# A change to a kernel

A Trainium2 kernel in raw Bass. Each change is traced through the code before it is run; then its result is given, and at the end why.

## The inputs

From the reference program:

~~~python
D_MODEL = 1024
BATCH = 1
SEQ = 256
DEPTH = 2
PLE_DIM = 256
MLA_HEADS = 8
MLA_NOPE = 64
MLA_ROPE = 32
MLA_V = 64
MLA_QK = MLA_NOPE + MLA_ROPE
MLA_Q_LORA = 384
MLA_KV_LORA = 128
ROPE_THETA = 10000.0
Q_BLOCK = 128
FNET_GROUPS = 4
GQA_Q_HEADS = 8
GQA_KV_HEADS = 2
GQA_GROUP = GQA_Q_HEADS // GQA_KV_HEADS
GQA_HEAD_DIM = 64
WINDOW = 128
WIN_BLOCK = 128
FFN_DIM = -(-8 * D_MODEL // (3 * 256)) * 256
RMS_EPS = 1e-6
IN_SPLITS = (MLA_Q_LORA, MLA_KV_LORA, MLA_ROPE,
             GQA_Q_HEADS * GQA_HEAD_DIM, GQA_KV_HEADS * GQA_HEAD_DIM, GQA_KV_HEADS * GQA_HEAD_DIM,
             D_MODEL, D_MODEL, D_MODEL)
IN_COLS = sum(IN_SPLITS)
N_HEADS = 16
HEAD_DIM = 64
ATTN_DIM = N_HEADS * HEAD_DIM
ROT_DIM = HEAD_DIM // 4
ROPE_THETA_2 = 500000.0
D_FF = 2816
FFN_RESIDUAL_WEIGHT = 0.5
N_A_LAYERS = DEPTH // 2
N_B_LAYERS = DEPTH - N_A_LAYERS
DILATION_PAIRS = ((128, 1), (512, 4), (2048, 16))
MOBA_BLOCK = 256
MOBA_TOPK = 3
MOBA_Q_CHUNK = 32
def setup_inputs(seed=0):
    out = dict(first_inputs(seed))
    for name, value in second_inputs(seed + 1).items():
        if name != "x":
            out[name + "_2"] = value
    return out
def setup_inputs(seed=0):
    import zlib
    import numpy as np
    out = dict(_drawn_inputs(seed))
    spreads = {}
    factors = {'mla_q_norm': 3.635,
     'gqa_sink': 5.743,
     'ffn1_norm_2': 8.0,
     'mix_norm_2': 8.0,
     'ffn2_norm_2': 8.0,
     'kv_norm_2': 8.0,
     'final_norm_2': 2.727}
    for name, (base, spread) in spreads.items():
        noise = np.random.default_rng([zlib.crc32(name.encode()), seed]).standard_normal(out[name].shape)
        drawn = base * np.exp(spread * noise) if base else spread * noise
        out[name] = __import__('jax').numpy.asarray(drawn.astype(out[name].dtype))
    for name, factor in factors.items():
        out[name] = (out[name] * factor).astype(out[name].dtype)
    return out
~~~

## The kernel

This version passes the check below. Parts that the changes do not touch are left out, as marked.

~~~python
import math
from contextlib import ExitStack
import numpy as np
import concourse.bass as bass
from concourse import mybir
P = 128
S = 256
T = S // P
D = 1024
DT = D // P
DEPTH = 2
PLE = 256
# ... lines 13 to 27 left out
FFN = 2816
CH = 256
NCH = FFN // CH
H2, HD2, ROT = 16, 64, 16
# ... lines 32 to 47 left out
UNITS_FFN = 3 * NCH
SPIN = "va"
def runs(*parts):
    return "".join(k * n for k, n in parts)
HALF1 = runs(("v", 6), ("a", 4), ("a", 2), ("v", 12), ("a", 4), ("v", 4), ("a", 2), ("v", 2),
# ... lines 53 to 59 stand in the diff
    0, 4, 6, 8, 10, 14, 18, 34, 36, 40, 44, 66)
TURN_FFN2 = ("v", 4 + 2 * NCH)
TURN2 = runs(TURN_FFN2, ("v", 4), ("a", 4), ("v", 4), ("a", 16), TURN_FFN2, ("v", 4),
             TURN_FFN2, ("v", 4), ("v", 4), ("a", 4), ("a", 16), TURN_FFN2)
SCORE1 = runs(("a", H1), ("v", H1))
SCORE2 = runs(("v", 2 * H2))
CLASSES = {
    "half": (HALF1, HALF2),
    "turn": (TURN1, TURN2),
    "score": (SCORE1, SCORE2),
    "gu": ("v" * (2 * NCH), "v" * (2 * NCH * 4)),
    "pair": ("v" * H1, "v" * H2),
# ... lines 72 to 74 left out
AHEAD_ONE, AHEAD_TWO = 6, 3
BASE = 1
BY_DMA = ("landed", "gain_in", "aux_in")
PER_LAYER = dict(
    landed=32 * UNITS1 // SLOTS, hi=UNITS1, lo=UNITS1,
    half_done=len(HALF1), turn_done=len(TURN1), score_done=2 * H1, gu_done=2 * NCH, pair_done=H1,
    half_hi=3 * FGROUPS, turn_hi=TURN1.count("v") - 6, pair_hi=H1,
    squared=14, inverse=14, gain_in=48, aux_in=32, silu=2 * NCH,
    h_ready=6, c_ready=2, x_ready=6, e_ready=2, merged=2,
    q_ready=1, k_ready=1, kc_ready=1, shift=2 * H1, expd=H1, probs=2 * H1, alibi=H1,
# ... lines 85 to 89 left out
PER_CHUNK = dict(landed=32, hi=3, lo=3, used=2, gu_done=2, gu_read_v=2, turn_done=2, turn_hi=2,
                 turn_read_v=2, silu=2)
def unit_ends():
# ... lines 93 to 98 left out
    def wide(units, hf):
        return [*plain(units - 1), ("half_done", hf + 2)]
    def ffn(gu, hf):
        out = [*plain(1), ("gu_done", gu + 2)]
        for c in range(1, NCH):
            out += [*plain(1), ("gu_done", gu + 2 * c + 2), *plain(1)]
        return [*out, ("half_done", hf + 2)]
# ... lines 106 to 112 left out
    for units, hf in ((4, HF_GA), (2, HF_BA), (4, HF_GC), (2, HF_BC),
                      (4, HF_OUT), (1, HF_PROJ)):
        one += wide(units, hf)
    one += ffn(0, HF_DOWN) + wide(4, HF_PG)
    assert len(one) == UNITS1
    per_layer, used = used, 0
# ... lines 119 to 126 stand in the diff
    def __init__(self):
        self.layer = None
        self.chunk = None
    def at(self, name, n):
# ... lines 131 to 142 left out
    def read(self, cls, k):
        one, two = CLASSES[cls]
        if self.layer is None and k >= 0:
            return two[k], f"{cls}_read_{two[k]}", two[: k + 1].count(two[k])
# ... lines 147 to 157 left out
def two_blocks(nc, A, out):
    ctx = ExitStack()
    with ctx:
# ... lines 161 to 170 left out
        act_hi = sb("act_hi", [P, DT, S], F32R)
        act_lo = sb("act_lo", [P, DT, S], F32R)
# ... lines 173 to 218 left out
        with block2:
            def b2(name, shape, dt=F32):
                return block2.enter_context(nc.sbuf_tensor(name, shape, dt))
            q2 = b2("q2", [P, T, D])
            k2 = b2("k2", [P, T, D])
            v2 = b2("v2", [P, T, D])
            qT2 = b2("qT2", [P, H2 // 2, S])
            kT2 = b2("kT2", [P, H2 // 2, S])
            o2_hi = b2("o2_hi", [P, DT, S], F32R)
            o2_lo = b2("o2_lo", [P, DT, S], F32R)
# ... lines 229 to 260 left out
        def _(sp):
            w = Place()
            def load(u, parts):
                sp.wait_ge(sem("lo"), w.at("lo", u - SLOTS + 1))
                assert len(parts) == 2
                for dst, src in parts:
                    sp.dma_start(dst, src).then_inc(landed[u % SLOTS], 16)
# ... lines 268 to 270 left out
            def wide(u, name, li, k0, n0=0):
                v = u_view(raw, u, 2, D)
                load(u, [(v[:, k:k + 1, :], block(name, li, k0 + k, 1, n0, D)) for k in range(2)])
            def ffn_units(u, names, li):
# ... lines 275 to 294 left out
                with sp.Fori(0, NCH - 3) as i:
# ... lines 296 to 301 left out
                gu(last, 0, (NCH - 1) * CH)
                gu(last + 1, 4, (NCH - 1) * CH)
                down(last + 2, (NCH - 2) * CH)
                down(last + 3, (NCH - 1) * CH)
            sp.dma_start(xs[:, :, :], A["x"][0, :, :].rearrange("(t p) n -> p t n", p=P)).then_inc(s_in["x"], 16)
            with sp.Fori(0, DEPTH) as li:
# ... lines 308 to 328 left out
                for u0, g0, br, name, tiles in ((U_GATE_A, 0, U_BR_A, "w_branch_a", 4),
                                                (U_GATE_C, 2, U_BR_C, "w_branch_c", 4)):
                    for j in range(4):
                        wide(u0 + j, "w_in", li, 2 * j, Z_SMALL + g0 * D)
                    for j in range(tiles // 2):
                        wide(br + j, name, li, 2 * j)
                for j in range(4):
                    wide(U_OUT + j, "w_out", li, 2 * j)
                wide(U_PROJ, "w_ple_proj", li, 0)
                ffn_units(U_FFN, ("w_ffn_gate", "w_ffn_up", "w_ffn_down"), li)
                for j in range(4):
                    wide(U_PGATE + j, "w_ple_gate", li, 2 * j)
# ... lines 341 to 346 left out
            for n in range(3):
                for j in range(4):
                    wide(u + j, "a_w_qkv_2", 0, 2 * j, n * D)
                u += 4
            for j in range(4):
                wide(u + j, "a_w_o_2", 0, 2 * j)
# ... lines 353 to 370 stand in the diff
                sp.dma_start(out[0, t * P:(t + 1) * P, :], ht[:, t, :]).then_inc(s_in["out"], 16)
            sp.wait_ge(s_in["out"], 16 * T)
        @blk.tensor
        def _(pe):
# ... lines 375 to 378 left out
            def was_read(cls, k):
                _, name, n = w.read(cls, k)
                pe.wait_ge(sem(name), w.at(name, n))
            def unit_there(u):
                pe.wait_ge(sem("lo"), w.at("lo", u + 1))
            def product(outs, hi, lo, whs, wls, start, stop):
                for o, a in zip(outs, whs):
                    nc.tensor.matmul(o, hi, a, start=start, stop=False)
                for o, a in zip(outs, wls):
                    nc.tensor.matmul(o, hi, a, start=False, stop=False)
                for o, a in zip(outs, whs):
                    last = nc.tensor.matmul(o, lo, a, start=False, stop=stop)
                return last
            def turn(k, src, n, rows=P, dst=None):
                free_before("turn", k)
# ... lines 394 to 397 left out
            def stay_warm(k, n):
                free_before("turn", k)
                for _ in range(n):
                    nc.tensor.transpose(ps[:, 2 + k % 2, 0:P], ident[:, :], ident[:, :])
            def rows(k, name, n, src=None, ahead=AHEAD_TWO):
                src = ht if src is None else src
                turned = [False, False]
                def turn_tile(t):
                    if not turned[t]:
                        turned[t] = True
                        pe.wait_ge(sem(name), w.at(name, n + t + 1))
                        for g in range(2):
                            turn(k + 2 * t + g, lambda j: src[:, t, (4 * g + j) * P:(4 * g + j + 1) * P], 4)
                def ready(t, kt):
                    if kt in (0, ahead):
                        turn_tile(0 if (t, kt) == (0, 0) else 1)
                    if kt % 4 == 0:
                        was_read("turn", k + 2 * t + kt // 4)
                return ready, turn_tile
            def wide_job(u, units, hf, hi, lo, ready=None, late=None):
                for j0 in range(0, units, 2):
                    for t in range(T):
                        for j in range(j0, min(j0 + 2, units)):
# ... lines 421 to 424 left out
                            if late and (j, t) == (units - 1, T - 1):
                                late()
                            vh, vl = u_view(whi, u + j, 2, D), u_view(wlo, u + j, 2, D)
                            for k in range(2):
# ... lines 429 to 432 left out
                                last = product(outs, hi[:, kt, t * P:(t + 1) * P], lo[:, kt, t * P:(t + 1) * P],
# ... lines 434 to 440 left out
            def ffn(u, gu, tn, hf, ready):
                def gate_up(u, gu, ready=None):
                    def tile(t):
                        free_before("gu", gu + t)
                        for j in range(2):
# ... lines 446 to 448 left out
                            for k in range(4):
# ... lines 450 to 452 left out
                                last = product([ps[:, t, :]], act_hi[:, kt, t * P:(t + 1) * P],
                                               act_lo[:, kt, t * P:(t + 1) * P],
# ... lines 455 to 459 left out
                def turn_hidden(n, tn, tiles=range(T)):
                    for t in tiles:
                        pe.wait_ge(sem("gu_read_v"), w.at("gu_read_v", n + t + 1))
                        turn(tn + t, lambda j: hid[:, t, j * P:(j + 1) * P], CH // P)
                def down(u, tn, tiles=range(T), start=False, stop=False):
                    unit_there(u)
                    vh, vl = u_view(whi, u, 2, D), u_view(wlo, u, 2, D)
                    for t in tiles:
                        if start:
                            free_before("half", hf + t)
                        was_read("turn", tn + t)
# ... lines 471 to 490 left out
                with pe.Fori(0, NCH - 3) as i:
# ... lines 492 to 494 left out
                u, gu, tn = u + UNITS_FFN - 4, gu + 2 * (NCH - 1), tn + 2 * (NCH - 1)
# ... lines 496 to 498 left out
                down(u + 2, tn - T, tiles=(0,))
                turn_hidden(gu, tn, tiles=(0,))
# ... lines 501 to 504 left out
            def head(i, sc, tn, q, k, v, causal):
# ... lines 506 to 513 left out
                def turn_probs():
                    free_before("turn", tn)
                    pe.wait_ge(sem("probs"), w.at("probs", sc + 1))
# ... lines 517 to 534 left out
            def attend(heads, scored, values):
                n = len(heads)
                for s in range(n):
                    for i in (s, s + 1) if s == 0 else (s + 1,):
                        if scored <= i < n:
                            heads[i][0]()
                    if s == 2:
                        was_read("half", values)
                    if s >= 2:
                        heads[s - 2][2]()
                    if s >= 1:
                        heads[s - 1][1]()
# ... lines 547 to 561 left out
            def layer1():
# ... lines 563 to 642 left out
                pe.wait_ge(sem("q_ready"), w.at("q_ready", 1))
# ... lines 644 to 648 left out
                for t in range(T):
                    for g in range(2):
                        turn(TN_K + 2 * t + g, lambda j: kfull[:, t, 4 * g + j, :], 4, QK)
                for k in (TN_QC + 1, TN_KC + 1, TN_Q + 3, TN_K + 3):
                    was_read("turn", k)
# ... lines 654 to 663 left out
                def half_job(i, hi, lo, tiles=range(T)):
# ... lines 665 to 667 left out
                    for t in tiles:
# ... lines 669 to 671 left out
                        for k in range(4):
                            last = product([ps[:, 4 + 2 * t, :]], hi[:, 4 * j + k, t * P:(t + 1) * P],
                                           lo[:, 4 * j + k, t * P:(t + 1) * P],
# ... lines 675 to 682 left out
                others += [lambda i=i: half_job(i, act_hi, act_lo) for i in range(4)]
                branch = [lambda i=i: half_job(i, four_hi, four_lo) for i in range(4, 7)]
                branch += [lambda t=t: half_job(7, four_hi, four_lo, (t,)) for t in range(T)]
                def first_branch():
                    was_read("half", HF_F + 3 * FGROUPS - 1)
# ... lines 688 to 690 left out
                def after_heads(t, kt):
                    if (t, kt) == (0, 1):
                        heads[-1][2]()
                    if kt == 0:
                        was_read("pair", H1 - T + t)
                wide_job(U_GATE_A, 4, HF_GA, act_hi, act_lo, after_heads)
                wide_job(U_BR_A, 2, HF_BA, co_hi, co_lo)
                wide_job(U_GATE_C, 4, HF_GC, act_hi, act_lo)
                pe.wait_ge(sem("aux_in"), w.at("aux_in", 32))
                for t in range(T):
                    turn(TN_P + t, lambda j: probT[:, 0, t, j * P:(j + 1) * P], PLE // P)
                merged, turn_merged = rows(TN_MERGE, "h_ready", 2)
                wide_job(U_BR_C, 2, HF_BC, oc_hi, oc_lo, late=lambda: turn_merged(0))
                wide_job(U_OUT, 4, HF_OUT, act_hi, act_lo, merged)
                for t in range(T):
                    was_read("turn", TN_P + t)
                wide_job(U_PROJ, 1, HF_PROJ, hid_hi, hid_lo)
                ffn(U_FFN, 0, TN_HID, HF_DOWN, rows(TN_FFN, "h_ready", 4, ahead=AHEAD_ONE)[0])
                stay_warm(TN_PLE, WARM_SHORT)
                wide_job(U_PGATE, 4, HF_PG, act_hi, act_lo, rows(TN_PLE, "x_ready", 2, xs)[0])
# ... lines 711 to 719 left out
            def h_rows(ahead=AHEAD_TWO):
                nonlocal tn, hr
                hr += 2
                tn += 4
                return rows(tn - 4, "h_ready", hr - 2, ahead=ahead)[0]
            def ffn_here():
                nonlocal u, gu, tn, hf
                ready = h_rows(AHEAD_ONE)
                ffn(u, gu, tn, hf, ready)
                u, gu, tn, hf = u + UNITS_FFN, gu + 2 * NCH, tn + 2 * NCH, hf + 2
                if tn < len(TURN2):
                    stay_warm(tn, WARM_SHORT)
            def wide_here(hi, lo, ready=None):
                nonlocal u, hf
                wide_job(u, 4, hf, hi, lo, ready)
                u, hf = u + 4, hf + 2
            def head_turner(name, n, src):
# ... lines 737 to 739 left out
                def turn_heads(e):
# ... lines 741 to 743 left out
                    turn(base + e, lambda j: src[:, t, (4 * g + j) * P:(4 * g + j + 1) * P], 4)
                return turn_heads, base + 3
            def beside(steps, ready=None):
                def call(t, kt):
                    if ready is not None:
                        ready(t, kt)
                    if (t, kt) in steps:
                        steps[t, kt]()
                return call
            def heads_here(sc):
                nonlocal tn
                heads = []
                for i in range(H2):
                    part = slice(HD2 * (i % 2), HD2 * (i % 2 + 1))
                    heads.append(head(i, sc + i, tn + i, halves2(qT2[part, i // 2, :]), kT2[part, i // 2, :],
                                      v2[:, :, i * HD2:(i + 1) * HD2], True))
                tn += H2
                return heads
            def output_job(heads, pair):
# ... lines 763 to 765 left out
                wide_here(o2_hi, o2_lo, beside({
                    (0, 0): lambda: was_read("pair", pair - 1), (0, 1): last_turn, (0, 2): heads[-1][2],
                    (1, 0): lambda: was_read("pair", pair)}))
            ffn_here()
            wide_here(act_hi, act_lo, h_rows())
            turn_q, last_q = head_turner("q_ready", 1, q2)
            wide_here(act_hi, act_lo, beside({(0, 4 + e): lambda e=e: turn_q(e) for e in range(4)}))
            turn_k, last_k = head_turner("k_ready", 1, k2)
            heads = heads_here(0)
            def first_score():
                for k in (last_q - 1, last_q, last_k - 1, last_k):
                    was_read("turn", k)
                heads[0][0]()
            steps = {(0, 4 + e): lambda e=e: turn_k(e) for e in range(4)}
            steps.update({(1, 5): first_score, (1, 6): heads[1][0]})
            wide_here(act_hi, act_lo, beside(steps))
# ... lines 782 to 801 stand in the diff
            return n % PER_LAYER["squared"] if w.layer is not None else n
        def soft_of(i):
            return [soft[:, n, i % 4, :] for n in range(5)]
        @blk.scalar
        def _(act):
            w = Place()
            done = [0]
            def split(n):
                for _ in range(n):
                    u = done[0]
                    if w.layer is None and u == len(ENDS2):
                        return
                    act.wait_ge(landed[u % SLOTS], w.at(f"landed{u % SLOTS}", 32 * (u // SLOTS + 1)))
                    if not at_start:
                        name, k = w.end_of(u - SLOTS)
                        act.wait_ge(sem(name), w.at(name, k))
                    words = unit_words(u) if w.layer is not None else UW
                    nc.scalar.activation(whi[:, u % SLOTS, 0:words], raw[:, u % SLOTS, 0:words], ACT.Copy)\
                        .then_inc(sem("hi"), 1)
                    done[0] += 1
            def turned_hi(k, dst, n=4):
                act.wait_ge(sem("turn_done"), w.at("turn_done", k + 1))
                nc.scalar.activation(dst, ps[:, 2 + k % 2, 0:n * P].rearrange("p (j c) -> p j c", j=n),
                                     ACT.Copy).then_inc(sem("turn_hi"), 1)
            def turned_copy(k, dst, n=4, rows=P):
# ... lines 827 to 836 stand in the diff
                return ps[:, 4 + 2 * (hf % 2):4 + 2 * (hf % 2) + banks, :].rearrange("p b n -> p (b n)")
            def square(n, src):
                words = src.shape[-1]
                act.wait_ge(sem("squared"), w.at("squared", n))
                nc.scalar.activation(junk[:, 0:words], src, ACT.Square, scale=float(words) ** -0.5,
                                     accum_out=stat[:, stat_of(w, n), 0:1])\
                    .then_inc(sem("squared"), 1)
            def ffn(gu, tn, silu_n):
                def silu(gu, t, tn=None):
                    act.wait_ge(sem("gu_done"), w.at("gu_done", gu + t + 1))
                    if tn is not None:
                        act.wait_ge(sem("turn_done"), w.at("turn_done", tn + t + 1))
                    nc.scalar.activation(hid[:, t, :], ps[:, t, 0:CH], ACT.Silu).then_inc(sem("silu"), 1)
                def hidden_hi(tn, tiles=range(T)):
                    for t in tiles:
                        turned_hi(tn + t, hid_hi[:, :, t * P:(t + 1) * P], CH // P)
                def chunk(gu, tn):
                    silu(gu, 0, tn)
                    hidden_hi(tn)
                    split(1)
                    silu(gu, 1, tn)
                    split(2)
                silu(gu, 0)
                split(1)
                silu(gu, 1)
                split(1)
                chunk(gu + 2, tn)
                with act.Fori(0, NCH - 3) as i:
                    w.chunk = i
                    chunk(gu + 4, tn + 2)
                w.chunk = None
                done[0] += 3 * (NCH - 4)
                last = NCH - 1
                gu, tn = gu + 2 * last, tn + 2 * last
                hidden_hi(tn - T)
                silu(gu, 0, tn - T)
                hidden_hi(tn, (0,))
                split(1)
                silu(gu, 1, tn - T)
                split(1)
                hidden_hi(tn, (1,))
                split(1)
            def exps(i, scale=None, sink_h=None, causal=False):
                _, nm, sm, _, es = soft_of(i)
                if causal:
                    _, name, k = w.read("score", i)
                    act.wait_ge(sem(name), w.at(name, k))
                else:
                    act.wait_ge(sem("shift"), w.at("shift", i + 1))
                if sink_h is not None:
                    nc.scalar.activation(es, nm, ACT.Exp, bias=sink[:, sink_h:sink_h + 1])
                for t in range(T):
                    cols = (t + 1) * P if causal else S
                    src = prob[:, i % PROBS, t, 0:cols] if scale is None else ps[:, i % 2, t * S:t * S + cols]
                    last = nc.scalar.activation(prob[:, i % PROBS, t, 0:cols], src, ACT.Exp, bias=nm[:, t:t + 1],
                                                scale=scale or (-1.0 if causal else 1.0),
                                                accum_out=sm[:, t:t + 1])
                last.then_inc(sem("expd" if scale is None else "score_read_a"), 1)
            def probs_turned(sc, tn, causal):
                act.wait_ge(sem("turn_done"), w.at("turn_done", tn + 1))
                bank = ps[:, 2 + tn % 2, :].rearrange("p (k n) -> p k n", k=T)
                if causal:
                    nc.scalar.activation(probT[:, sc % 2, 0, :], bank[:, 0, :], ACT.Copy)
                    nc.scalar.activation(probT[:, sc % 2, 1, P:S], bank[:, 1, P:S], ACT.Copy)\
                        .then_inc(sem("turn_read_a"), 1)
                else:
                    nc.scalar.activation(probT[:, sc % 2, :, :], bank, ACT.Copy).then_inc(sem("turn_read_a"), 1)
            def pair_hi(pair, dst):
                act.wait_ge(sem("pair_done"), w.at("pair_done", pair + 1))
                nc.scalar.activation(dst, ps[:, 5 + 2 * (pair % 2), 0:S], ACT.Copy).then_inc(sem("pair_hi"), 1)
            def layer1():
                turned_rows_hi(TN_MIX, (1,))
# ... lines 909 to 914 left out
                for t in range(T):
                    turned_hi(TN_C + t, co_hi[:, :, t * P:(t + 1) * P])
# ... lines 917 to 950 left out
                def head_exps(i):
                    if i < H1:
                        exps(i, scale=float(QK) ** -0.5)
                    elif i < heads:
                        exps(i, sink_h=i - H1)
# ... lines 956 to 995 left out
                for t in range(T):
                    turned_hi(TN_P + t, hid_hi[:, :, t * P:(t + 1) * P], PLE // P)
                split(1)
                turned_rows_hi(TN_MERGE, (0,))
                split(1)
                turned_rows_hi(TN_MERGE, (1,))
# ... lines 1002 to 1019 left out
                turned_rows_hi(TN_FFN, (0,))
                copy_proj(1)
                split(1)
                turned_rows_hi(TN_FFN, (1,))
                ffn(0, TN_HID, 0)
                square_half(10, HF_DOWN)
                square_half(11, HF_DOWN + 1)
                turned_rows_hi(TN_PLE, (0,))
                split(1)
                turned_rows_hi(TN_PLE, (1,))
# ... lines 1030 to 1043 left out
                turned_rows_hi(len(TURN1) + TN_MIX, (0,))
# ... lines 1045 to 1058 left out
            turned_rows_hi(TN_MIX, (0,))
# ... lines 1060 to 1067 left out
                assert done[0] == UNITS1 + SLOTS, done
            w.layer = None
            done[0] = SLOTS
            sq, tn, hf, gu, hv = T, 0, 0, 0, 0
# ... lines 1072 to 1085 stand in the diff
                        square_tile(hv - T, t)
                    sq += T
            def ffn_here():
                nonlocal tn, hf, gu, hv
                ffn(gu, tn, 0)
                tn, hf, gu, hv = tn + 2 * NCH, hf + T, gu + 2 * NCH, hv + T
            def copy_out(dst, early=None, between=None, late=False):
                nonlocal hf
                split(1)
                if early is not None:
                    early()
                split(1)
                for t in range(T):
                    if t == 1 and between is not None:
                        between()
                    half_there(hf + t)
                    nc.scalar.activation(dst[:, t, :], half_bank(hf + t, 2), ACT.Copy)\
                        .then_inc(sem("half_read_a"), 1)
                    if between is None and (t == 0 or not late):
                        split(1)
                hf += T
            def turn_queries():
                nonlocal tn
                for t in range(T):
                    for g in range(2):
                        turned_copy(tn + 2 * t + g, qT2[:, 4 * g:4 * g + 4, t * P:(t + 1) * P])
                tn += 4
            def attend(sc, first=0):
                nonlocal tn
                for s in range(first, H2 + 2):
                    if s < H2:
                        exps(sc + s, causal=True)
                    if s >= 2 and s % 2:
                        pair = (s - 2) // 2
                        pair_hi((sc // 2) + pair, o2_hi[:, pair, :])
                    if 1 <= s <= H2:
                        probs_turned(sc + s - 1, tn + s - 1, True)
                tn += H2
            turned_rows_hi(tn, (1,))
            tn += 4
            ffn_here()
            next_rows()
# ... lines 1128 to 1145 stand in the diff
            tn += 4
            ffn_here()
# ... lines 1148 to 1156 stand in the diff
            for t in range(T):
                square_tile(hv - T, t)
        @blk.vector
        def _(dve):
# ... lines 1161 to 1167 left out
            def split(n):
                for _ in range(n):
                    u = done[0]
                    if w.layer is None and u == len(ENDS2):
                        return
                    dve.wait_ge(sem("hi"), w.at("hi", u + 1))
                    words = unit_words(u) if w.layer is not None else UW
                    nc.vector.tensor_tensor(wlo[:, u % SLOTS, 0:words], raw[:, u % SLOTS, 0:words],
                                            whi[:, u % SLOTS, 0:words].bitcast(F32), ALU.subtract)\
                        .then_inc(sem("lo"), 1)
                    done[0] += 1
            def rest(dst, src, hi):
                return nc.vector.tensor_tensor(dst, src, hi.bitcast(F32), ALU.subtract)
            hi_n = [0]
            def turned_lo(k, dst, hi, n=4):
                hi_n[0] += 1
                dve.wait_ge(sem("turn_hi"), w.at("turn_hi", hi_n[0]))
                rest(dst, ps[:, 2 + k % 2, 0:n * P].rearrange("p (j c) -> p j c", j=n), hi)\
                    .then_inc(sem("turn_read_v"), 1)
            def turned_copy(k, dst, n=4, rows=P):
# ... lines 1188 to 1198 stand in the diff
                return ps[:, 4 + 2 * (hf % 2):4 + 2 * (hf % 2) + banks, :].rearrange("p b n -> p (b n)")
            def scaled(n, g, dst, src, cols=None):
                dve.wait_ge(sem("inverse"), w.at("inverse", n + 1))
                dve.wait_ge(sem(f"gain_in{g % 2}"), w.at(f"gain_in{g % 2}", 16 * (g // 2 + 1)))
                row = gains[:, g % 2, :] if cols is None else gains[:, g % 2, cols[0]:cols[1]]
                return nc.vector.scalar_tensor_tensor(dst, src, stat[:, stat_of(w, n), 1:2], row,
                                                      ALU.mult, ALU.mult)
            def ffn(gu, tn):
                def times_up(gu, t):
                    dve.wait_ge(sem("silu"), w.at("silu", gu + t + 1))
                    nc.vector.tensor_tensor(hid[:, t, :], hid[:, t, :], ps[:, t, CH:2 * CH], ALU.mult)\
                        .then_inc(sem("gu_read_v"), 1)
                def hidden_lo(tn, tiles=range(T)):
                    for t in tiles:
                        at = (slice(None), slice(None), slice(t * P, (t + 1) * P))
                        turned_lo(tn + t, hid_lo[at], hid_hi[at], CH // P)
                def chunk(gu, tn):
                    times_up(gu, 0)
                    hidden_lo(tn)
                    split(1)
                    times_up(gu, 1)
                    split(2)
                times_up(gu, 0)
                split(1)
                times_up(gu, 1)
                split(1)
                chunk(gu + 2, tn)
                with dve.Fori(0, NCH - 3) as i:
                    w.chunk = i
                    chunk(gu + 4, tn + 2)
                w.chunk = None
                done[0] += 3 * (NCH - 4)
                hi_n[0] += T * (NCH - 4)
                gu, tn = gu + 2 * (NCH - 1), tn + 2 * (NCH - 1)
                hidden_lo(tn - T)
                times_up(gu, 0)
                hidden_lo(tn, (0,))
                split(1)
                times_up(gu, 1)
                split(1)
                hidden_lo(tn, (1,))
            def shifts(i, add=None, scale=1.0, sink_h=None, causal=False):
                mx, nm, _, _, _ = soft_of(i)
                dve.wait_ge(sem("score_done"), w.at("score_done", i + 1))
                if add is None:
                    link(nc.vector.tensor_reduce(mx, ps[:, i % 2, :].rearrange("p (t n) -> p t n", t=T),
                                                 AX.X, ALU.max))
                    nc.vector.tensor_scalar(nm, mx, -scale, None, ALU.mult).then_inc(sem("shift"), 1)
# ... lines 1247 to 1250 left out
                if sink_h is None:
                    for t in range(T):
                        cols = (t + 1) * P if causal else S
                        last = nc.vector.tensor_tensor_reduce(
                            out=prob[:, i % PROBS, t, 0:cols], in0=ps[:, i % 2, t * S:t * S + cols],
                            in1=add[:, t, 0:cols], scale=-scale, scalar=3e38, op0=ALU.add, op1=ALU.min,
# ... lines 1257 to 1259 left out
                for t in range(T):
                    cols = (t + 1) * P if causal else S
                    last = nc.vector.tensor_tensor_reduce(
                        out=prob[:, i % PROBS, t, 0:cols], in0=ps[:, i % 2, t * S:t * S + cols],
                        in1=add[:, t, 0:cols], scale=scale, scalar=-3e38, op0=ALU.add, op1=ALU.max,
# ... lines 1265 to 1270 left out
            def normalise(i, ready, with_sink=False, causal=False):
# ... lines 1272 to 1276 left out
                for t in range(T):
                    cols = (t + 1) * P if causal else S
# ... lines 1279 to 1281 left out
            def pair_lo(pair, dst, hi):
                dve.wait_ge(sem("pair_hi"), w.at("pair_hi", pair + 1))
                rest(dst, ps[:, 5 + 2 * (pair % 2), 0:S], hi).then_inc(sem("pair_read_v"), 1)
# ... lines 1285 to 1293 left out
            def layer1():
                nonlocal half_hi
                half_hi = 0
                turned_rows_lo(TN_MIX, 1)
# ... lines 1298 to 1316 left out
                for t in range(T):
                    at = (slice(None), slice(None), slice(t * P, (t + 1) * P))
                    turned_lo(TN_C + t, co_lo[at], co_hi[at])
# ... lines 1320 to 1353 left out
                def other(x):
# ... lines 1355 to 1366 left out
                    if x == 0:
                        done[0] += 2
                        dve.wait_ge(sem("lo"), w.at("lo", done[0]))
                    if x != 7:
                        split(1)
                def times_gate(dst, t, n0, n1, gate_hf, src):
                    _, name, k = w.read("half", gate_hf)
                    dve.wait_ge(sem(name), w.at(name, k))
                    nc.vector.tensor_tensor(dst[:, t, n0:n1], gate[:, t, n0:n1], src, ALU.mult)\
# ... lines 1376 to 1378 left out
                for s in range(heads + 1):
                    head_shifts(s + 1)
                    if s >= 1 and s % 2 == 0:
                        pair = (s - 1) // 2
                        k = pair % (H1 // 2)
                        hi, lo = (co_hi, co_lo) if pair < H1 // 2 else (oc_hi, oc_lo)
                        pair_lo(pair, lo[:, k, :], hi[:, k, :])
# ... lines 1386 to 1400 left out
                for t in range(T):
                    at = (slice(None), slice(None), slice(t * P, (t + 1) * P))
                    turned_lo(TN_P + t, hid_lo[at], hid_hi[at], PLE // P)
                add_branch(0, HF_GC, HF_BC, "h_ready")
                turned_rows_lo(TN_MERGE, 0)
                split(1)
                add_branch(1, HF_GC + 1, HF_BC + 1, "h_ready")
                turned_rows_lo(TN_MERGE, 1)
# ... lines 1409 to 1413 left out
                turned_rows_lo(TN_FFN, 0)
# ... lines 1415 to 1417 left out
                turned_rows_lo(TN_FFN, 1)
                ffn(0, TN_HID)
                residual(10, 4, HF_DOWN, 0)
                turned_rows_lo(TN_PLE, 0)
# ... lines 1422 to 1424 left out
                turned_rows_lo(TN_PLE, 1)
# ... lines 1426 to 1440 left out
                turned_rows_lo(len(TURN1) + TN_MIX, 0)
# ... lines 1442 to 1453 left out
            turned_rows_lo(TN_MIX, 0)
# ... lines 1455 to 1460 left out
            for src, dst in ((posk[:, :], ki), (posq[:, :], posi)):
                parts(nc.vector.tensor_scalar(dst[:, 0, :], src, 12, None, ALU.arith_shift_right))
                parts(nc.vector.tensor_scalar(dst[:, 1, :], src, 4095, None, ALU.bitwise_and))
# ... lines 1464 to 1490 left out
            def add_tile(t, scale):
                half_there(hf + t)
                if scale is None:
                    nc.vector.tensor_tensor(xs[:, t, :], xs[:, t, :], half_bank(hf + t, 2), ALU.add)\
                        .then_inc(sem("half_read_v"), 1)
# ... lines 1496 to 1511 stand in the diff
                ffn(gu, tn)
                tn, gu = tn + 2 * NCH, gu + 2 * NCH
            def turn_keys():
# ... lines 1515 to 1519 left out
            def attend(sc, mask_n, early=0):
                nonlocal tn
                dve.wait_ge(s_in["mask"], 16 * mask_n)
                for i in range(H2):
                    head_turns[sc + i] = tn + i
                for s in range(H2 + 3):
                    if s < H2:
                        shifts(sc + s, add=mask, scale=float(HD2) ** -0.5, causal=True)
                    if s >= 4 and s % 2 == 0:
                        pair = (s - 3) // 2
                        pair_lo(sc // 2 + pair, o2_lo[:, pair, :], o2_hi[:, pair, :])
                    if s == 0:
                        split(early)
                    if 1 <= s <= H2:
                        normalise(sc + s - 1, ("expd", sc + s), causal=True)
                tn += H2
            turned_rows_lo(tn, 1)
            tn += 4
            ffn_here()
            add_and_norm(0.5)
            split(9)
            hf += 3 * T
            tn += 4
            turn_keys()
            split(1)
            attend(0, 1, early=1)
# ... lines 1546 to 1557 stand in the diff
            n, tn = n + T, tn + 4
            ffn_here()
# ... lines 1560 to 1570 stand in the diff
                add_tile(t, 0.5)
                scaled(n + t, n // 2, ht[:, t, :], xs[:, t, :]).then_inc(sem("result"), 1)
        @blk.gpsimd
        def _(pool):
# ... lines 1575 to 1591 left out
            def rotate(src, dst, c, s, n_heads, half, ready):
                tiles = src[0].shape[1]
                words = tiles * n_heads * half
                flat = alibi[:, :, :, :].rearrange("p a t n -> p (a t n)")
                prod = [flat[:, k * words:(k + 1) * words].rearrange("p (t h c) -> p t h c", t=tiles, h=n_heads)
                        for k in range(4)]
                shape = [P, tiles, n_heads, half]
# ... lines 1599 to 1604 left out
                if dst[0].shape[2] != n_heads:
                    a, b, c_, d = (q.to_broadcast(list(dst[0].shape)) for q in prod)
                for t in range(tiles):
                    nc.gpsimd.tensor_tensor(dst[0][:, t], a[:, t], b[:, t], ALU.subtract)
                    last = nc.gpsimd.tensor_tensor(dst[1][:, t], c_[:, t], d[:, t], ALU.add)
                last.then_inc(sem(ready), 1)
            def layer1(li):
# ... lines 1612 to 1628 left out
                rotate(halves, halves, cs1[:, 0], cs1[:, 1], H1, r, "q_ready")
                pool.wait_ge(sem("q_ready"), w.at("q_ready", 1))
# ... lines 1631 to 1634 left out
                for i in range(H1):
# ... lines 1636 to 1640 left out
                    if i == 1:
                        for u in (U_GATE_B, U_GATE_B + 1):
                            pool.wait_ge(sem("lo"), w.at("lo", u))
                            pool.wait_ge(sem("hi"), w.at("hi", u + 1))
                            nc.gpsimd.tensor_tensor(wlo[:, u % SLOTS, :], raw[:, u % SLOTS, :],
                                                    whi[:, u % SLOTS, :].bitcast(F32), ALU.subtract)\
                                .then_inc(sem("lo"), 1)
# ... lines 1648 to 1733 left out
            def norm_here():
                nonlocal n
                for t in range(T):
                    inverse(n + t)
                n += T
                if n // 2 + 1 < 8:
                    load_gain(first_row + n // 2 + 1, (n // 2 + 1) % 2, ("h_ready", n))
            def rotate_heads(buf, ready, after, n_ready):
                v = buf[:, :, :].rearrange("p t (h c) -> p t h c", h=H2)
                for t in range(T):
                    one = slice(t, t + 1)
                    pool.wait_ge(sem("half_read_a"), w.at("half_read_a", after - T + t + 1))
                    halves = (v[:, one, :, 0:ROT // 2], v[:, one, :, ROT // 2:ROT])
                    rotate(halves, halves, cs2[:, 0, one], cs2[:, 1, one], H2, ROT // 2, ready)
                    pool.wait_ge(sem(ready), w.at(ready, T * (n_ready - 1) + t + 1))
# ... lines 1749 to 1754 left out
            load_gain(first_row + 2, 0, ("h_ready", 2))
            norm_here()
            rotate_heads(q2, "q_ready", 2, 1)
            rotate_heads(k2, "k_ready", 4, 1)
            norm_here()
            load_mask(1)
            norm_here()
# ... lines 1762 to 1768 stand in the diff
    i = np.arange(S)
    angle = 2 * np.pi * (np.outer(i, i) % S) / S
    c, s = np.cos(angle) / 16.0, np.sin(angle) / 16.0
    dft = np.concatenate([c, -s, s], axis=1).astype(np.float32)
# ... lines 1773 to 1787 left out
_WEIGHTS = ("w_in", "w_uq", "w_ukv", "w_branch_a", "w_branch_b", "w_branch_c", "w_out", "w_ffn_gate",
            "w_ffn_up", "w_ffn_down", "w_ple_proj", "w_ple_gate", "ffn1_w_gate_2", "ffn1_w_up_2",
            "ffn1_w_down_2", "ffn2_w_gate_2", "ffn2_w_up_2", "ffn2_w_down_2", "a_w_qkv_2", "a_w_o_2",
            "kv_w_2", "b_w_q_2", "b_w_o_2")
def device_arrays(inputs):
# ... lines 1793 to 1806 left out
    arrays.update(host_constants())
# ... lines 1808 to 1819 left out
~~~

## The check

Each version is built for the chip and then run in the instruction-level simulator with its race detector on. The run must end, and the outputs must be finite and agree with the reference within bounds. A version can fail by a data race, a semaphore race, a deadlock, NaN or inf, wrong values, a read of memory that it has not written, or a refusal by the build. The simulator fills memory that was never written with NaN and refuses most reads of bytes that still belong to an earlier tile. The race detector takes semaphore waits and drains, with what follows from them, as order. Queue order serves between TensorE's matmuls and transposes, except in the row-tile case below; on another engine it does not order a compute instruction's write after an earlier compute instruction's read, whatever the distance. It also counts as data races, when nothing orders them, two engines on one PSUM bank and 32-partition quadrant, reads included; two matmuls from different row tiles of one tiling mode into one bank and quadrant; and two Pool instructions in which different Q7 cores both read or both write the same 16 partitions, the cores being counted from each operand's start partition. A wait on an engine's compute instruction covers its earlier compute instructions. Most reads of SBUF or PSUM bytes last written under another tensor's name are refused, padding included.

## Change 1, to the kernel above

~~~diff
--- before.py
+++ after.py
@@ -53,7 +53,7 @@
              ("a", 2), ("v", 2), ("v", 2), ("a", 2), ("v", 2), ("a", 2))
 HF_Z, HF_UQ, HF_UKV, HF_F, HF_GB, HF_BB, HF_GA, HF_BA, HF_GC, HF_BC, HF_OUT, HF_PROJ, HF_DOWN, HF_PG = (
     0, 6, 10, 12, 24, 28, 32, 34, 36, 38, 40, 42, 44, 46)
-HALF2 = runs(("v", 2), ("a", 6), ("v", 2), ("v", 2), ("a", 4), ("v", 2), ("a", 2), ("v", 2), ("v", 2))
+HALF2 = runs(("v", 2), ("a", 6), ("v", 2), ("v", 2), ("a", 2), ("v", 2), ("a", 4), ("v", 2), ("v", 2))
 TURN1 = runs(("v", 4), ("v", 2), ("a", 2), ("v", 2), ("a", 4), ("v", 4), ("a", 16), ("v", 2),
              ("v", 4), ("v", 4), ("v", 2 * NCH), ("v", 4))
 TN_MIX, TN_C, TN_QC, TN_KC, TN_Q, TN_K, TN_HEAD, TN_P, TN_MERGE, TN_FFN, TN_HID, TN_PLE = (
@@ -119,8 +119,8 @@
     two = ffn(0, 0)
     for n in range(4):
         two += wide(4, 2 + 2 * n)
-    two += ffn(2 * NCH, 10) + wide(4, 12) + wide(4, 14) + ffn(4 * NCH, 16)
-    two += wide(4, 18) + wide(4, 20) + ffn(6 * NCH, 22)
+    two += ffn(2 * NCH, 10) + wide(4, 12) + ffn(4 * NCH, 14)
+    two += wide(4, 16) + wide(4, 18) + wide(4, 20) + ffn(6 * NCH, 22)
     return one, two, per_layer
 ENDS1, ENDS2, PER_LAYER["used"] = unit_ends()
 class Place:
@@ -353,18 +353,21 @@
             u += 4
             ffn_units(u, ffn2, 0)
             u += UNITS_FFN
-            for n in range(2):
+            def shared(u, n):
                 for j in range(4):
                     v = u_view(raw, u + j, 2, D)
                     load(u + j, [(v[:, k, :], A["kv_w_2"][(2 * j + k) * P:(2 * j + k + 1) * P, n * D:(n + 1) * D])
                                  for k in range(2)])
-                u += 4
+            shared(u, 0)
+            u += 4
             ffn_units(u, ffn1, 1)
             u += UNITS_FFN
-            for name in ("b_w_q_2", "b_w_o_2"):
-                for j in range(4):
-                    wide(u + j, name, 0, 2 * j)
-                u += 4
+            for j in range(4):
+                wide(u + j, "b_w_q_2", 0, 2 * j)
+            shared(u + 4, 1)
+            for j in range(4):
+                wide(u + 8 + j, "b_w_o_2", 0, 2 * j)
+            u += 12
             ffn_units(u, ffn2, 1)
             for t in range(T):
                 sp.wait_ge(sem("result"), t + 1)
@@ -782,20 +785,17 @@
             attend(heads, 2, hf - 1)
             output_job(heads, H2 // 2 - 1)
             ffn_here()
-            wide_here(act_hi, act_lo, h_rows())
-            wide_here(act_hi, act_lo)
-            values_read = hf - 1
+            wide_here(o2_hi, o2_lo, h_rows())
             ffn_here()
             ready = h_rows()
             turn_k, last_k = head_turner("k_ready", 2, k2)
             wide_here(act_hi, act_lo, beside({(1, 4 + e): lambda e=e: turn_k(e) for e in range(4)}, ready))
             turn_q, last_q = head_turner("q_ready", 2, q2)
-            for e in range(4):
-                turn_q(e)
             heads = heads_here(H2)
-            for k in (last_k - 1, last_k, last_q - 1, last_q):
-                was_read("turn", k)
-            attend(heads, 0, values_read)
+            steps = {(0, 4 + e): lambda e=e: turn_q(e) for e in range(4)}
+            steps.update({(1, 5): first_score, (1, 6): heads[1][0]})
+            wide_here(o2_hi, o2_lo, beside(steps))
+            attend(heads, 2, hf - 1)
             output_job(heads, H2 - 1)
             ffn_here()
         def stat_of(w, n):
@@ -827,10 +827,10 @@
                 act.wait_ge(sem("turn_done"), w.at("turn_done", k + 1))
                 nc.scalar.activation(dst, ps[0:rows, 2 + k % 2, 0:n * P].rearrange("p (j c) -> p j c", j=n),
                                      ACT.Copy).then_inc(sem("turn_read_a"), 1)
-            def turned_rows_hi(k, tiles=range(T)):
+            def turned_rows_hi(k, tiles=range(T), dst=act_hi):
                 for t in tiles:
                     for g in range(2):
-                        turned_hi(k + 2 * t + g, act_hi[:, 4 * g:4 * g + 4, t * P:(t + 1) * P])
+                        turned_hi(k + 2 * t + g, dst[:, 4 * g:4 * g + 4, t * P:(t + 1) * P])
             def half_there(hf):
                 act.wait_ge(sem("half_done"), w.at("half_done", hf + 1))
             def half_bank(hf, banks=1):
@@ -1072,14 +1072,14 @@
             def square_tile(ready, t):
                 act.wait_ge(sem("half_read_v"), w.at("half_read_v", ready + t + 1))
                 square(sq + t, xs[:, t, :])
-            def next_rows(early=0, again=False):
+            def next_rows(early=0, again=False, dst=act_hi):
                 nonlocal sq, tn
                 square_tile(hv - T, 0)
                 split(early)
-                turned_rows_hi(tn, (0,))
+                turned_rows_hi(tn, (0,), dst)
                 square_tile(hv - T, 1)
                 split(1)
-                turned_rows_hi(tn, (1,))
+                turned_rows_hi(tn, (1,), dst)
                 sq, tn = sq + T, tn + 4
                 if again:
                     for t in range(T):
@@ -1128,18 +1128,17 @@
             copy_out(q2)
             copy_out(k2, early=turn_queries)
             tn += 4
-            def first_head():
-                exps(0, causal=True)
-                split(1)
-            copy_out(v2, between=first_head)
+            def first_head(sc):
+                exps(sc, causal=True)
+                split(1)
+            copy_out(v2, between=lambda: first_head(0))
             attend(0, 1)
             split(3)
             hf, hv = hf + T, hv + T
             next_rows(early=1)
             ffn_here()
-            next_rows(again=True)
-            copy_out(k2)
-            copy_out(v2, late=True)
+            next_rows(again=True, dst=o2_hi)
+            copy_out(k2, late=True)
             turned_rows_hi(tn, (0,))
             split(1)
             turned_rows_hi(tn, (1,))
@@ -1148,9 +1147,9 @@
             next_rows()
             tn += 4
             copy_out(q2)
-            turn_queries()
-            attend(H2)
-            split(2)
+            copy_out(v2, early=turn_queries, between=lambda: first_head(H2))
+            attend(H2, 1)
+            split(3)
             hf, hv = hf + T, hv + T
             next_rows(early=1)
             ffn_here()
@@ -1188,11 +1187,11 @@
                 dve.wait_ge(sem("turn_done"), w.at("turn_done", k + 1))
                 nc.vector.tensor_copy(dst, ps[0:rows, 2 + k % 2, 0:n * P].rearrange("p (j c) -> p j c", j=n))\
                     .then_inc(sem("turn_read_v"), 1)
-            def turned_rows_lo(k, t=None):
+            def turned_rows_lo(k, t=None, lo=act_lo, hi=act_hi):
                 for tt in range(T) if t is None else (t,):
                     for g in range(2):
                         at = (slice(None), slice(4 * g, 4 * g + 4), slice(tt * P, (tt + 1) * P))
-                        turned_lo(k + 2 * tt + g, act_lo[at], act_hi[at])
+                        turned_lo(k + 2 * tt + g, lo[at], hi[at])
             def half_there(hf):
                 dve.wait_ge(sem("half_done"), w.at("half_done", hf + 1))
             def half_bank(hf, banks=1):
@@ -1496,16 +1495,16 @@
                 else:
                     nc.vector.scalar_tensor_tensor(xs[:, t, :], half_bank(hf + t, 2), scale, xs[:, t, :],
                                                    ALU.mult, ALU.add).then_inc(sem("half_read_v"), 1)
-            def add_and_norm(scale=None):
+            def add_and_norm(scale=None, lo=act_lo, hi=act_hi):
                 nonlocal n, tn, hf
                 add_tile(0, scale)
                 norm_tile(0)
                 add_tile(1, scale)
-                turned_rows_lo(tn, 0)
+                turned_rows_lo(tn, 0, lo, hi)
                 split(1)
                 norm_tile(1)
                 split(1)
-                turned_rows_lo(tn, 1)
+                turned_rows_lo(tn, 1, lo, hi)
                 n, tn, hf = n + T, tn + 4, hf + T
             def ffn_here():
                 nonlocal tn, gu
@@ -1546,12 +1545,11 @@
             split(3)
             add_and_norm()
             ffn_here()
-            add_and_norm(0.5)
-            split(4)
+            add_and_norm(0.5, o2_lo, o2_hi)
             for t in range(T):
                 norm_tile(t)
             split(3)
-            hf += 2 * T
+            hf += T
             turned_rows_lo(tn, 0)
             split(1)
             turned_rows_lo(tn, 1)
@@ -1560,11 +1558,11 @@
             add_and_norm(0.5)
             split(2)
             turn_keys()
-            split(2)
-            hf += T
+            split(4)
+            hf += 2 * T
             tn += 4
-            attend(H2, 2)
-            split(2)
+            attend(H2, 2, early=1)
+            split(3)
             add_and_norm()
             ffn_here()
             for t in range(T):
@@ -1762,7 +1760,7 @@
             rotate_heads(k2, "k_ready", 8, 2)
             norm_here()
             norm_here()
-            rotate_heads(q2, "q_ready", 12, 2)
+            rotate_heads(q2, "q_ready", 10, 2)
             norm_here()
             norm_here()
 def host_constants():
~~~

### Trace

1. Hunks in order.
- `HALF2`: readers of half banks 4-7 become v2 a6 v2 v2 a2 v2 a4 v2 v2.
- `unit_ends`: second-block units become ffn, 4 wides, ffn, K, ffn, q, V, o, ffn.
- SP: `shared(u, n)` streams K, and V now sits between q and o.
- PE: K and V multiply `o2_hi/o2_lo`; V comes after q, with `turn_q` and `first_score` inside it; `values_read` is gone.
- ACT: `dst` on row turns; `copy_out` order and splits.
- DVE: `lo`/`hi` on row turns; `split(4)` dropped after the kv norm; later splits 2+2+2 become 2+4+1+3; `hf` steps.
- Pool: the q2 rotation waits for 10 instead of 12.

2. `HALF2` against the jobs. The PE half indices are ffn 0-1, q 2-3, k 4-5, v 6-7, o 8-9, ffn 10-11, K 12-13, ffn 14-15, q 16-17, V 18-19, o 20-21, ffn 22-23. The new string gives v at 0-1, a at 2-7, v at 8-11, a at 12-13, v at 14-15, a at 16-19, v at 20-23. It matches, and so do the `ENDS2` arguments 10, 12, 14, 16, 18, 20, 22. SP order K, ffn, q, V, o, ffn has the same 4+33+4+4+4+33 units.

3. Counters. DVE `hf`: 10→12 in `add_and_norm`, +T gives 14, the next gives 16, +2T gives 20, then 22. Good. ACT copies increment `half_read_a` to 8 after K and 10 after q, so `rotate_heads(q2, "q_ready", 10, 2)` waits for exactly the q copies.

4. Do the reused `o2` buffers get overwritten too early? ACT writes kv rows into `o2_hi` after `turn_done` of a turn that PE issues after the first output job. A wait on a PE compute instruction covers its earlier compute instructions. DVE follows through `turn_hi`. In the second attention `pair_hi` waits `pair_done`, issued after the whole V job. No hazard.

5. Late binding: `first_score` reads `last_q`, `last_k` and `heads` when called, and all are reassigned before `steps` is built. `attend(heads, 2, hf - 1)` waits for half 19, the V tile 1 copy, before the pair in bank 5. This closes.

6. Number of slots. `PER_CHUNK` has `landed=32` for each `landed{slot}`, and one unit adds 2 × 16 = 32. A chunk has 3 units (`lo=3`, `hi=3`), and the loop's static slot numbers must repeat each trip. One unit per slot per chunk gives SLOTS = 3.

7. Split totals. With NCH = 11, `ffn` on ACT splits 2+3+3·8+3 = 32, on DVE 31. K starts at unit 33+16+33 = 82. ACT reaches 3+32+17+32+1 = 85 after `next_rows(again=True, ...)`. DVE has two ffns (62), then 2+9+1+1+3+2 = 18 and 2 more in `add_and_norm`: start + 82. The later totals (K segment 5 on ACT, 6 on DVE; q/V/o segment 13 and 14) each fell or rose by 4, so the sums remain right. Sums do not show placement, which step 8 checks.

8. The DVE start value is in left-out lines. Can unit 85 have been split by the end of `add_and_norm(0.5, o2_lo, o2_hi)`? Unit 85 shares slot 82 % 3 = 85 % 3 = 1 with unit 82. ACT issues the `whi` copy for 85 only after `w.end_of(u - SLOTS)`, the end of unit 82, which includes its tile 1 product. That product needs `o2_lo` rows of tile 1, written by `turned_rows_lo(tn, 1, lo, hi)`, the last call of `add_and_norm`. DVE's split waits `sem("hi") >= u + 1`. So lo of 85 cannot precede that call, whatever the start. With start 3, `done[0]` is exactly 85, covering units 82, 83, 84.

9. What follows on DVE? The new text is
`for t in range(T): norm_tile(t)` and only then `split(3)`. The removed `split(4)` stood before the loop and split 85 to 88. Thus lo of unit 85, the fourth K unit, is now issued after both `norm_tile` calls.

10. What does that norm wait for? The body of `norm_tile` is left out, but its printed tool is `scaled`, which begins `dve.wait_ge(sem("inverse"), w.at("inverse", n + 1))`. The second-block DVE norms are A (qkv), B (ffn), C (kv), D (the repeated ones), E (q), F (ffn), G (final): seven pairs. Pool has seven `norm_here()` calls: one, then rotations of q2 and k2, one, `load_mask(1)`, one, then `rotate_heads(k2, "k_ready", 8, 2)`, two, the q2 rotation, two. D's `inverse` is therefore issued by Pool after `rotate_heads(k2, ..., 8, 2)`.

11. What does the rotation wait for? `half_read_a` ≥ 8 - 2 + 0 + 1 = 7, then 8: ACT's copies of K tiles 0 and 1. ACT's `half_there(12)` waits for `half_done` 13. In `wide_job` the order is j0 = 0 (t0, t1), then j0 = 2 (t0: j = 2, 3). K tile 0 is complete only after unit 82+3 = 85, for which PE needs `lo` ≥ 86 through `unit_there`.

12. The cycle: DVE `norm_tile(0)` for D waits for Pool's `inverse`; Pool sits in the K rotation waiting for ACT's copy; ACT waits for K's `half_done`; PE waits for lo of unit 85; DVE issues that split only after `norm_tile`. Could another engine supply lo of 85? Pool's printed split serves only `U_GATE_B` units in `layer1`. Could ACT hi suffice? No: PE reads `wlo` as well. Before the change `split(4)` needed hi of 85-88, which ACT gives inside `copy_out(k2)` after the ends of 82-85, so DVE reached the norm without needing D.

13. The other changed place. After the ffn before q, DVE is at q base + 3, `split(2)` takes q unit 3 and V unit 0, and `turn_keys` waits for turns at (1,4..7) of q, whose units are all ready. `split(4)` then takes V units 1-3 and the first o unit, where hi of the last comes after ACT's `turn_queries`. PE's `turn_q` at V (0,4..7) needs V units 2 and 3, already among the earlier splits. `early=1` waits for ACT's split in `first_head`, after the score that DVE serves first. No cycle there.

14. Weighing. Index counts and buffer reuse hold up, and no race appears. The cycle at the K job does not depend on timing: three slots cannot hold four K units, and the fourth split sits behind a norm that needs the finished K tile. The remaining doubt is the unseen body of `norm_tile`, expected to call `scaled`. The forecast is a deadlock in the second block, before any output is written.

Verdict before the run: it deadlocks (chance of passing: 4 in 100).

### Result

The version deadlocked.

~~~text
DeadlockException: Deadlock detected!
simulate(): machine quiescent with 47 timeline(s) still parked — deadlock:
  core 0 I-10650: parked on SemWait { wait: SyncWait { sync_type: semaphore, id: 128, ant_name: Some("half_read_a"), wait_mode: sem_ge_imm, wait_value: Some(44), wait_reg: None }, receive_overhead_ns: 35 }
  core 0 I-5068: parked on SemWait { wait: SyncWait { sync_type: semaphore, id: 101, ant_name: Some("lo"), wait_mode: sem_ge_imm, wait_value: Some(231), wait_reg: None }, receive_overhead_ns: 29 }
[cut]
~~~

## Trying a fix

Step 12's cycle. `half_read_a` 44 fits Pool's K rotation: 2 × 18 copies, `BASE`, 7. `lo` 231 is likely PE's wait for unit 85. The message is cut. Removing `split(4)` set it off; one `split(1)` must precede the norms, leaving two of `split(3)` behind them.

~~~diff
--- before.py
+++ after.py
@@ -1547,7 +1547,8 @@
             ffn_here()
             add_and_norm(0.5, o2_lo, o2_hi)
+            split(1)
             for t in range(T):
                 norm_tile(t)
-            split(3)
+            split(2)
             hf += T
             turned_rows_lo(tn, 0)
~~~

Unit 85's hi copy needs only the end of unit 82, so the early split can finish, PE can complete both K tiles, and Pool reaches the repeated norm. The total stays three, ending at 88 before `turned_rows_lo`. The V job then follows the first attention's pattern, and its counts agree. What remains is a race or count in left-out lines that the deadlock hid, such as a reuse of `o2_hi`; it looks unlikely. Chance of passing: 88 in 100.

The patched version passed the check.

The pass confirms that one split ahead of the repeated norms ends the cycle; the patched version was not run on a chip. It cures the fault and gives up no part of the change. "must precede the norms" is too strong: Pool's order is another place. "needs only the end of unit 82" omits `landed`. The 88 and the unit behind `lo` rest on left-out lines.

## Why change 1 failed

The rule is that a producer's in-order stream may not put a wait for a result in front of the step which that result needs. It comes from each engine's program order together with the semaphore waits between DVE, Pool, ACT and PE. Before the change, `split(4)` ran ahead of the repeated norms, so the low part of unit 85 did not wait for them. By the code's semaphore waits a chip would hang as well (not run).

The trace in hindsight. Steps 8 to 12 decided it, and they hold. Step 8's bound does not depend on the DVE start; only the exact count of 85 assumes a start of 3. Step 10 rested on the left-out body of `norm_tile`, and the result fits that reading without showing the body. Step 13's claim of no cycle at V agrees with the pass, since the patched version keeps that code.

To carry over. When a step moves behind a wait in its engine's program order, as the weight split moves behind the norm here, follow the awaited semaphore through the other engines' program order, and check whether it, or an earlier wait there, needs the result of the step that was moved.
